# A change to a kernel

A Trainium2 kernel in raw Bass. Each change is traced through the code before it is run; then its result is given, and at the end why.

## The inputs

From the reference program:

~~~python
D_MODEL = 1024
BATCH = 1
SEQ = 512
DEPTH = 2
GRID_W = 64
CTX_LEN = 256
EPS = 1e-6
ROPE_BASE = 10000.0
HEAD_DIM = 64
SWA_HEADS = 6
SWA_KV_HEADS = 2
SWA_WINDOW = 128
SWA_BLOCK = 128
GDN_HEADS = 6
GDN_DK = 64
GDN_DV = 64
GDN_CONV = 5
GDN_CHUNK = 64
MLA_HEADS = 4
MLA_Q_RANK = 192
MLA_KV_RANK = 128
MLA_NOPE = 64
MLA_ROPE = 32
MLA_V = 64
MLA_BLOCK = 128
D_MIX = SWA_HEADS * HEAD_DIM + GDN_HEADS * GDN_DV + MLA_HEADS * MLA_V
GDN_QKV = 2 * GDN_HEADS * GDN_DK + GDN_HEADS * GDN_DV
PROJ_SPLITS = (SWA_HEADS * HEAD_DIM, SWA_KV_HEADS * HEAD_DIM, SWA_KV_HEADS * HEAD_DIM,
               GDN_QKV, GDN_HEADS * GDN_DV, 4 * GDN_HEADS,
               MLA_Q_RANK, MLA_KV_RANK, MLA_ROPE)
D_PROJ = sum(PROJ_SPLITS)
N_EXPERTS = 64
MOE_TOP_K = 8
MOE_GROUPS = 8
MOE_TOPK_GROUPS = 4
D_EXPERT = 256
D_SHARED = 256
ROUTED_SCALE = 2.5
MOE_BLOCK = 128
kernel_name = "hybrid_dit_hymba_swa_gdn_mla_moe"
~~~

The reference program's inputs, by name, type and shape:

~~~text
x: float32 [1, 512, 1024]
c: float32 [1, 1024]
ctx: float32 [1, 256, 1024]
c_ctx: float32 [1024]
ada_w: float32 [2, 1024, 6144]
ada_b: float32 [2, 6144]
mix_norm_pre: float32 [2, 1024]
mix_norm_post: float32 [2, 1024]
ffn_norm_pre: float32 [2, 1024]
ffn_norm_post: float32 [2, 1024]
w_in: float32 [2, 1024, 2552]
w_out: float32 [2, 1024, 1024]
swa_sink: float32 [2, 6]
gdn_conv_w: float32 [2, 5, 1152]
gdn_a_log: float32 [2, 2, 6]
gdn_dt_bias: float32 [2, 2, 6]
gdn_norm_w: float32 [2, 64]
mla_q_norm: float32 [2, 192]
mla_w_uq: float32 [2, 192, 384]
mla_kv_norm: float32 [2, 128]
mla_w_ukv: float32 [2, 128, 512]
router_w: float32 [2, 1024, 64]
router_bias: float32 [2, 64]
expert_w_gate: float32 [2, 64, 1024, 256]
expert_w_up: float32 [2, 64, 1024, 256]
expert_w_down: float32 [2, 64, 256, 1024]
shared_w_gate: float32 [2, 1024, 256]
shared_w_up: float32 [2, 1024, 256]
shared_w_down: float32 [2, 256, 1024]
~~~

## The kernel

This version passes the check below. Parts that the changes do not touch are left out, as marked.

~~~python
import numpy as np
import concourse.bass as bass
from concourse import mybir
from contextlib import ExitStack
F32 = mybir.dt.float32
I32 = mybir.dt.int32
ACT = mybir.ActivationFunctionType
ALU = mybir.AluOpType
AX = mybir.AxisListType
P = 128
D = 1024
DK = D // P
NLAYER = 2
SEQ, CTXN = 512, 256
NLT, NT = SEQ // P, (SEQ + CTXN) // P
NTOK = NT * P
# ... lines 17 to 19 left out
GH = 6
# ... lines 21 to 39 left out
NE, TOPK, DE = 64, 8, 256
# ... lines 41 to 45 left out
QUAD = 32
QUADS = P // QUAD
# ... lines 48 to 54 left out
    parts, at = {}, {}
# ... lines 56 to 98 left out
        at[k] = (n, n + v.shape[1])
# ... lines 100 to 106 left out
    at, n = {}, 0
    for k, w in COLS + ROWS:
        at[k] = (n, n + w)
# ... lines 110 to 113 left out
        self.eng, self.sem, self.n = eng, sem, 0
# ... lines 115 to 154 left out
ARENA_WORDS = 53208
WRING = 5
LOW = 3
WSLOT = DK * 2 * DE + 2 * D
# ... lines 159 to 161 left out
def build(nc, A, out):
# ... lines 163 to 168 left out
    h2_quads = h2_dram.rearrange("t (a n) -> (t a) n", a=QUADS)
# ... lines 170 to 174 left out
    with outer:
        arena = Arena(outer.enter_context(nc.sbuf_tensor("arena", [P, ARENA_WORDS], F32)), ARENA_WORDS)
        sbuf = arena.take
# ... lines 178 to 210 left out
        def phase_modulation(xt, x_in):
            NB = 4
            st, S = ExitStack(), Sems(nc, "mod")
            with st:
# ... lines 215 to 220 left out
                w_in = [S(f"w_in{r}") for r in range(NB)]
# ... lines 222 to 343 left out
                self.x_out, self.w_in = self.sems("x_out"), self.sems("w_in")
        def phase_front(l, nq, vb, featroom, lateroom, X, x_in, nxt):
            early, late = carve(featroom), carve(lateroom)
            xt, sq, hh = front_rows(featroom, l)
# ... lines 348 to 362 left out
            with st:
                hT = sbuf(st, "hT", [P, DK, NTOK])
# ... lines 365 to 386 left out
                w_in, up_in = [nxt.w_in if l and r == 0 else S(f"w_in{r}") for r in range(3)], S("up_in")
# ... lines 388 to 806 left out
        def phase_attention(l, nq, vb, sqT, skT, mqT, mkT, mv, cat):
# ... lines 808 to 818 left out
            NU = len(units)
# ... lines 820 to 994 left out
        def phase_gdn_prepare(l, vb, feat, gqT, gkT, U, WT, QT, IT, KO, gS):
# ... lines 996 to 998 left out
            GW = GH * CHUNK
            LAST = NLEV - 1
            with st:
                X = sbuf(st, "Xl", [P, 4, GW])
# ... lines 1003 to 1037 left out
                with nc.Block() as block:
# ... lines 1039 to 1223 left out
                    def _(dve):
# ... lines 1225 to 1246 left out
                        def mask(G, v):
                            for d in range(2):
# ... lines 1249 to 1251 left out
                                nc.vector.tensor_tensor(v6(X[:, c]), v6(psum[:, 4 + c, 0:GW]), b6(cst("level", lo, lo + CHUNK)), ALU.mult).then_inc(x_done[c], 1)
# ... lines 1253 to 1278 left out
        def load_cat(sp, i, ct, sz, c_in):
            for a, b in ((0, SWA_H * HD), ((SWA_H + GH) * HD, D)):
                sp.dma_start(ct[:, i % 2, a:b], cat_dram[i * P:(i + 1) * P, a:b]).then_inc(c_in[i % 2], 16)
            sp.dma_start(sz[:, i % 2], gate_dram[i * P:(i + 1) * P, :]).then_inc(c_in[i % 2], 16)
        def phase_gdn_scan(l, nq, U, WT, QT, IT, KO, gS, ob, wo, ct, sz, w_in, c_in):
# ... lines 1284 to 1293 left out
            with st:
# ... lines 1295 to 1303 left out
                with nc.Block() as block:
                    @block.sync
                    def _(sp):
                        for i in range(2):
                            load_cat(sp, i, ct, sz, c_in)
                            if i == 0:
                                sp.dma_start(wo[:, :, :], A["w_out"][l]).then_inc(w_in, 16)
                    @block.gpsimd
                    def _(pool):
                        nc.gpsimd.memset(state[:, :, :], 0.0).then_inc(zeroed, 1)
                        nc.gpsimd.memset(decayed[:, :, :], 0.0).then_inc(zeroed, 1)
                        for t in range(NSTEP):
# ... lines 1316 to 1322 left out
                            if t and wanted[t - 1] and second_visit(t - 1):
                                pool.wait_ge(dec_done, 2 * t)
                                pool.wait_ge(o_copied, 2 * n_out[t])
                                for d in range(2):
                                    i, r = orders[d][t - 1] // 2, orders[d][t - 1] % 2
                                    nc.gpsimd.tensor_tensor(ob[half(r), i], ob[half(r), i], late[half(r), t % 2], ALU.add).then_inc(added, 1)
# ... lines 1329 to 1331 left out
                        for d in range(2):
                            i, r = orders[d][NSTEP - 1] // 2, orders[d][NSTEP - 1] % 2
                            nc.gpsimd.tensor_tensor(ob[half(r), i], ob[half(r), i], late[half(r), NSTEP % 2], ALU.add).then_inc(added, 1)
# ... lines 1335 to 1402 left out
        def token_weights(ch, i, wk, route_keep):
            sel, wn, d8, big = route_keep
            V = nc.vector
            ch(V.tensor_tensor(big[:, :, :], sel[:, i].unsqueeze(1).to_broadcast([P, 8, NE]),
                               d8[:, i].unsqueeze(2).to_broadcast([P, 8, NE]), ALU.is_equal))
            ch(V.tensor_tensor(big[:, :, :], big[:, :, :], wn[:, i].unsqueeze(1).to_broadcast([P, 8, NE]), ALU.mult))
            ch(V.tensor_reduce(wk[:, i], big[:, :, :], AX.X, ALU.add))
# ... lines 1410 to 1416 stand in the diff
            NB, NU = n_blocks(nq), n_units(nq)
            NUC, NBC = NU + 2, NB + 2 * HALVES
            T_LATE, T_FREE, T_END = plan_at(nq)
            wo, rows, cT, ct = merge_room(W)
            kinds = [(2, "mix_post", False), (4, "ffn_pre", True), (3, None, False)]
            spreads = [(j, s) for s in range(2 if nq > NLT else 1) for j in range(3)]
# ... lines 1423 to 1433 stand in the diff
                su_ = sbuf(st, "ups", [P, 2, DE])
                hid = sbuf(st, "hids", [P, 2, DE])
                hTe = sbuf(st, "hTes", [P, 2, DE])
# ... lines 1437 to 1460 left out
                fifth = sbuf(st, "fifth", [1, NBC])
                sel, wn, d8, big = route_keep
                yb = hh
# ... lines 1464 to 1473 stand in the diff
                    S("ssy_done"), S("ms2"), S("p2"), S("x_ready"), S("ssx_done"), S("ms3"), S("p3"), S("h_ready"))
                turned_c, hT_ready, lg_prod, score_done, step, mh_set = (
                    S("turned_c"), S("hT_ready"), S("lg_prod"), S("score_done"), S("step"), S("mh_set"))
                gu_prod, silu_done, up_done, hid_ready, hid_turned, hTe_ready, dn_prod, yb_ready = (
                    S("gu_prod"), S("silu_done"), S("up_done"), S("hid_ready"), S("hid_turned"), S("hTe_ready"), S("dn_prod"), S("yb_ready"))
# ... lines 1479 to 1485 left out
                with nc.Block() as block:
                    @block.sync
                    def _(sp):
                        def load(i):
# ... lines 1490 to 1492 left out
                            if i >= 3:
                                sp.wait_ge(x_out[i % 3], 16 * (i // 3))
# ... lines 1495 to 1499 left out
                        sp.dma_start(wr[:, :, :], A["router"][l]).then_inc(wr_in, 16)
                        for i in range(2, nq):
                            load(i)
                            if i == 2:
                                sp.dma_start(w_gu[:, :, :], A["w_gu"][l * (NE + 1)]).then_inc(ws_in, 16)
# ... lines 1505 to 1521 stand in the diff
                        pool.wait_ge(mh_set, 1)
                        def power(wait, r, sem, i):
                            pool.wait_ge(wait, i + 1)
                            nc.gpsimd.tensor_tensor(r[:, i], r[:, i], mh[:, 0:r.shape[2]], ALU.pow).then_inc(sem, 1)
# ... lines 1526 to 1533 left out
                            pool.wait_ge(up_done, t + 1)
                            if t >= 2:
                                pool.wait_ge(hid_turned, t - 1)
                            nc.gpsimd.tensor_tensor(hid[:, t % 2], sg[:, t % 2], su_[:, t % 2], ALU.mult).then_inc(hid_ready, 1)
# ... lines 1538 to 1548 stand in the diff
                        def square_head(i):
                            if i >= 2:
                                act.wait_ge(ms1, i - 1)
                            nc.scalar.activation(sq[:, i % 2], ob[:, i], ACT.Square).then_inc(gate_done, 1)
# ... lines 1553 to 1562 left out
                        def square_x(i):
                            act.wait_ge(x_ready, i + 1)
                            act.dma_start(xres[i * P:(i + 1) * P, :], xt[i % 3]).then_inc(x_out[i % 3], 16)
                            nc.scalar.activation(tt[:, :], xt[i % 3], ACT.Square, accum_out=r3[:, i]).then_inc(ssx_done, 1)
                        def take_h(i):
                            act.wait_ge(turned_c, i + 1)
                            act.dma_start(h2_dram[i * P:(i + 1) * P, :], hh[:, i % 2]).then_inc(h_out[i % 2], 16)
                            nc.scalar.copy(two(hT[:, i]), psum[:, 6:8, :]).then_inc(hT_ready, 1)
# ... lines 1571 to 1573 left out
                        def gate_shared(t):
                            act.wait_ge(gu_prod, t + 1)
                            if t >= 2:
                                act.wait_ge(hid_ready, t - 1)
                            nc.scalar.activation(sg[:, t % 2], psum[:, 2 + t % 2, 0:DE], ACT.Silu).then_inc(silu_done, 1)
                            nc.scalar.copy(su_[:, t % 2], psum[:, 2 + t % 2, DE:2 * DE]).then_inc(up_done, 1)
                        def take_hidden(t):
                            act.wait_ge(hid_turned, t + 1)
                            if t >= 2:
                                act.wait_ge(dn_prod, t - 1)
                            nc.scalar.copy(hTe[:, t % 2], psum[:, 7, 0:DE]).then_inc(hTe_ready, 1)
                        def take_shared(t):
                            act.wait_ge(dn_prod, t + 1)
                            r = t % 2
                            if t < 2:
                                act.wait_ge(h_out[r], 16 * len(range(r, nq, 2)))
                            else:
                                act.wait_ge(y_out[r], 16 * (t // 2))
                            nc.scalar.copy(two(yb[:, r]), psum[:, 4:6, :]).then_inc(yb_ready, 1)
                            act.wait_ge(yb_ready, t + 1)
                            act.dma_start(y_dram[t * P:(t + 1) * P, :], yb[:, r]).then_inc(y_out[r], 16)
# ... lines 1595 to 1634 left out
                    def _(pe):
# ... lines 1636 to 1643 left out
                        def project(i):
                            if i == 0:
                                pe.wait_ge(w_in, 16)
# ... lines 1647 to 1664 left out
                        def logits(i):
                            if i == 0:
                                pe.wait_ge(wr_in, 16)
# ... lines 1668 to 1672 left out
                        def shared_in(t):
                            if t == 0:
                                pe.wait_ge(ws_in, 32)
# ... lines 1676 to 1682 left out
                            last.then_inc(gu_prod, 1)
# ... lines 1684 to 1691 left out
                        def shared_out(t):
# ... lines 1693 to 1699 left out
                            last.then_inc(dn_prod, 1)
                        def position(i):
                            for j in range(i + 1):
                                last = nc.tensor.matmul(psum[:, 0, i * NE:(i + 1) * NE], cst("before") if j == i else cst("ones"), M[:, j],
                                                        start=(j == 0), stop=(j == i))
# ... lines 1705 to 1729 left out
                        def deal_tokens():
                            pe.wait_ge(dealt_ready, 1)
                            for b in range(QUADS):
                                for a in range(QUADS):
                                    last = nc.tensor.matmul(psum[a * QUAD:(a + 1) * QUAD, 1, b * NU:(b + 1) * NU], cst("ident", b * QUAD, (b + 1) * QUAD),
                                                            tokf[:, :], start=True, stop=True)
                            last.then_inc(dealt, 1)
# ... lines 1737 to 1767 left out
                        for s in range(2, nq + 2):
                            if s < nq:
                                shared_in(s)
                            if s == 2:
# ... lines 1772 to 1783 stand in the diff
                        V = nc.vector
                        hv = lambda ap: ap.rearrange("p (h e) -> p h e", e=HD)
                        two = lambda ap: ap.rearrange("p (b n) -> p b n", b=2)
                        def gate(i):
                            dve.wait_ge(gate_done, i + 1)
                            ch(V.tensor_reduce(r1[:, i], hv(sq[:, i % 2]), AX.X, ALU.add))
                            V.tensor_scalar(r1[:, i], r1[:, i], 1.0 / HD, EPS, ALU.mult, ALU.add).then_inc(ms1, 1)
                            dve.wait_ge(c_in[i % 2], 48 * (i // 2) + 48)
# ... lines 1792 to 1796 left out
                        def residual(i):
# ... lines 1798 to 1808 left out
                            if i >= 2:
                                dve.wait_ge(turned_c, i - 1)
                                dve.wait_ge(h_out[i % 2], 16 * (i // 2))
                            ch(V.scalar_tensor_tensor(out=hh[:, i % 2], in0=xt[i % 3], scalar=r3[:, i],
                                                      in1=rows[:, 1, s], op0=ALU.mult, op1=ALU.mult))
                            V.tensor_tensor(hh[:, i % 2], hh[:, i % 2], rows[:, 2, s], ALU.add).then_inc(h_ready, 1)
                        def choose(i):
# ... lines 1816 to 1838 left out
                            V.tensor_scalar(M[:, i], wn[:, i], -2 * BIG, None, ALU.is_lt).then_inc(m_ready, 1)
# ... lines 1840 to 1886 left out
                        V.tensor_tensor(sel[:, :, :], pos, tmpe[:, :].unsqueeze(1).to_broadcast([P, nq, NE]), ALU.add).then_inc(pos_taken, 1)
# ... lines 1888 to 1905 left out
                        for r in range(3):
                            dve.wait_ge(x_out[r], 16 * len(range(r, nq, 3)))
                        for i in range(nq):
# ... lines 1909 to 1911 left out
                                            p8[:, i].unsqueeze(2).to_broadcast([P, TOPK, P]), ALU.is_equal)
                            V.tensor_tensor(bo[i % 2], cst("iota", 0, NU).unsqueeze(1).to_broadcast([P, TOPK, NU]),
                                            b8[:, i].unsqueeze(2).to_broadcast([P, TOPK, NU]), ALU.is_equal).then_inc(same_ready, 1)
# ... lines 1915 to 1920 stand in the diff
                        V.tensor_scalar(idx[:, 0:NU].rearrange("p u b -> p b u"), psum[:, 1, 0:QUADS * NU].rearrange("p (b u) -> p b u", b=QUADS),
                                        float(QUADS), cst("quad", 0, 1), ALU.mult, ALU.add).then_inc(idx_done, 1)
                        ch(V.memset(bf[:, NB:NBC], float(NE)))
# ... lines 1924 to 1930 left out
                        ch(V.scalar_tensor_tensor(out=bf[:, 0:NBC], in0=fifth[:, :], scalar=-float(WRING), in1=bf[:, 0:NBC], op0=ALU.mult, op1=ALU.add))
                        ch(V.tensor_scalar(bf[:, 0:NBC], bf[:, 0:NBC], float(WSLOT), None, ALU.mult))
                        ch(V.tensor_scalar(bf[:, T_FREE:T_FREE + NE], ends[0:1, :], HALVES - 1.0, None, ALU.add))
                        ch(V.tensor_scalar(bf[:, T_END - 1:T_END], ends[0:1, NE - 1:NE], -1.0, None, ALU.add))
# ... lines 1935 to 1947 stand in the diff
            with st:
                sbuf(st, "W_top", [P, (WRING - LOW - 1) * WSLOT], place=w0 + (LOW + 1) * WSLOT)
                GU, DN = DK * 2 * DE, 2 * D
                late_gu = sbuf(st, "late_gu", [P, GU])
                late_dn = sbuf(st, "late_dn", [P, DN])
                yb = [sbuf(st, f"yb{r}", [P, D]) for r in range(2)]
                sg = sbuf(st, "sg", [P, 2, DE])
# ... lines 1955 to 1961 stand in the diff
                gu_done, silu_done, hid_ready = S("gu_done"), S("silu_done"), S("hid_ready")
                hturned, hT_ready, left_done, yv_ready, ys_ready = S("hturned"), S("hT_ready"), S("left_done"), S("yv_ready"), S("ys_ready")
                stores_done = S("stores_done")
# ... lines 1965 to 1967 left out
                def slot(eng, u, h):
                    return eng.value_load(plan[0:1, bass.ds(HALVES * u + h, 1)], min_val=0, max_val=(WRING - 1) * WSLOT)
                def late_expert(eng, u):
                    return eng.value_load(plan[0:1, bass.ds(u + T_LATE, 1)], min_val=2, max_val=NE - 1)
# ... lines 1972 to 2007 stand in the diff
                            sp.dma_start(rows, source[0:nq * P, :].rearrange("(i p) d -> p i d", p=P)).then_inc(rows_in, 16)
                        sp.wait_ge(rows_in, 32)
# ... lines 2010 to 2022 stand in the diff
                            with pool.If(later > j):
                                gather(2 * j + 4)
                                gather(2 * j + 5)
                    @block.tensor
                    def _(pe):
                        half = lambda h: slice(h * BR, (h + 1) * BR)
                        rows_of = lambda k, h: slice(k * P + h * BR, k * P + (h + 1) * BR)
                        def gate_up(u, r, at):
                            pe.wait_ge(lg_ready, u + 1)
                            pe.wait_ge(xT_ready, u + 1)
# ... lines 2033 to 2039 left out
                            last.then_inc(gu_done, 1)
# ... lines 2041 to 2047 left out
                        def down(u, r, at):
                            pe.wait_ge(hT_ready, u + 1)
                            pe.wait_ge(ldn_ready, u + 1)
                            for n, bank, free, sem in ((0, LEFT, ys_ready, left_done), (1, RIGHT, yv_ready, units_done)):
                                if not (isinstance(u, int) and u == 0):
                                    pe.wait_ge(free, u)
                                for j in range(2):
                                    c = j * D + n * 512
                                    nc.tensor.matmul(psum[half(0), bank, :], hT[r][:, rows_of(j, 0)], W[:, bass.ds(at + GU + c, 512)],
                                                     start=(j == 0), stop=(j == 1))
# ... lines 2058 to 2066 stand in the diff
                        with pe.Fori(0, NU // 2 - 1) as i:
                            with pe.If(later > i):
                                at = [slot(pe, 2 * i + 1 + r, 0) for r in range(3)]
                                for r in range(2):
# ... lines 2071 to 2073 left out
                        for r in range(2):
                            pe.wait_ge(gathered[r], 16 * QUADS * later + 32 * QUADS)
# ... lines 2076 to 2078 left out
                    def _(act):
                        def gate(u, r):
                            act.wait_ge(gu_done, u + 1)
                            nc.scalar.activation(sg[:, r], psum[:, 2 + r, 0:DE], ACT.Silu).then_inc(silu_done, 1)
                        def send(u, r, n):
                            act.wait_ge(left_done, u + 1)
                            act.wait_ge(y_out[r], n)
                            nc.scalar.copy(yb[r][:, 0:512], psum[:, LEFT, :]).then_inc(ys_ready, 1)
                            act.wait_ge(ys_ready, u + 1)
# ... lines 2088 to 2099 stand in the diff
                        e, at = late_expert(act, 2), slot(act, 2, 1)
                        gate(1, 1)
                        copy_gu(e, at)
                        send(0, 0, 16)
                        with act.Fori(0, NU // 2 - 1) as i:
                            with act.If(later > i):
                                for r in range(2):
                                    e, at = late_expert(act, 2 * i + r + 3), slot(act, 2 * i + r + 3, 1)
                                    gate(2 * i + r + 2, r)
                                    copy_gu(e, at)
                                    send(2 * i + r + 1, 1 - r, 16 * i + 16 + 16 * r)
                        send(2 * later + 1, 1, 16 * later + 16)
                        for r in range(2):
                            act.wait_ge(y_out[r], 16 * later + 32)
                            nc.scalar.copy(sg[:, r, 0:2], yb[r][:, 0:2]).then_inc(stores_done, 1)
# ... lines 2115 to 2124 stand in the diff
                            nc.vector.tensor_tensor(hid[r][:, :], sg[:, r], psum[:, 2 + r, DE:2 * DE], ALU.mult).then_inc(hid_ready, 1)
                        def take_hidden(u, r):
                            dve.wait_ge(hturned, u + 1)
                            nc.vector.tensor_copy(hT[r][:, :], psum[:, 4, 0:DE]).then_inc(hT_ready, 1)
                        def take_x(u, r, n):
                            dve.wait_ge(gathered[r], n)
                            dve.wait_ge(gu_done, u - 1)
                            turn_rows(r, xg, xT).then_inc(xT_ready, 1)
                        def right(u, r, n):
                            dve.wait_ge(units_done, u + 1)
# ... lines 2135 to 2145 stand in the diff
                        take_hidden(0, 0)
                        take_x(2, 0, 2 * 16 * QUADS)
                        e, at = late_expert(dve, 2), slot(dve, 2, 1)
                        product(1, 1)
                        copy_gu(e, at)
                        right(0, 0, 16)
                        with dve.Fori(0, NU // 2 - 1) as i:
# ... lines 2153 to 2165 left out
        def phase_combine(l, nq, dest, wk, xs, ys, nxt):
            follow = (lambda i: 0 <= i < NLT) if nxt else (lambda i: False)
            NG = 2 * TOPK
# ... lines 2169 to 2172 left out
            with st:
# ... lines 2174 to 2187 left out
                hh = diag
                rs = sbuf(st, "rs3", [P, NT, 2])
                mh = sbuf(st, "mh5", [P, 1])
                gathered = [S(f"gathered{q}") for q in range(NG)]
                x_out = nxt.x_out if nxt else S("x_out")
# ... lines 2193 to 2196 left out
                with nc.Block() as block:
                    @block.sync
                    def _(sp):
                        for i in range(nq):
                            sp.wait_ge(x_ready, i + 1)
                            dst = out[0, i * P:(i + 1) * P, :] if last_layer else xres[i * P:(i + 1) * P, :]
                            sp.dma_start(dst, xnew(i)).then_inc(x_out, 16)
                            if nxt and i == NLT - 1:
                                sp.wait_ge(x_out, 16 * NLT)
                                sp.wait_ge(hx_ready, NLT - 1)
                                sp.dma_start(nxt.wt.rearrange("p (k n) -> p k n", n=384),
                                             A["w_gdn"][l + 1][:, :, 0:384]).then_inc(nxt.w_in, 16)
                        if not nxt:
                            sp.wait_ge(x_out, 16 * nq)
                    @block.gpsimd
                    def _(pool):
# ... lines 2213 to 2218 left out
                        for i in range(nq):
                            for k in range(TOPK):
# ... lines 2221 to 2224 left out
                                nc.gpsimd.indirect_dma_start(G[i % 2][:, k], None, y_dram,
                                                             bass.IndirectOffsetOnAxis(ap=dest[:, i, k:k + 1], axis=0)
                                                             ).then_inc(gathered[n % NG], 16)
# ... lines 2228 to 2239 left out
                    def _(act):
# ... lines 2241 to 2251 left out
                        def square_next(i):
# ... lines 2253 to 2255 left out
                            nc.scalar.activation(hh[:, i % 2], xs[:, i], ACT.Square, accum_out=hss[:, i:i + 1]).then_inc(sqx_done, 1)
                        def scale_next(i):
                            act.wait_ge(sqx_done, i + 1)
                            act.wait_ge(xr_done, i + 1)
                            nc.scalar.mul(hh[:, i % 2], xs[:, i], hss[:, i:i + 1]).then_inc(hx_ready, 1)
# ... lines 2261 to 2284 left out
                        if nxt:
                            act.wait_ge(hx_taken, NLT)
                    @block.tensor
                    def _(pe):
# ... lines 2289 to 2293 left out
                        for i in range(nq):
# ... lines 2295 to 2298 left out
                            for k in range(TOPK):
                                n = i * TOPK + k
                                pe.wait_ge(gathered[n % NG], 16 * (n // NG) + 16)
# ... lines 2302 to 2314 left out
                    def _(dve):
# ... lines 2316 to 2335 left out
                        def finish(i):
# ... lines 2337 to 2344 left out
                            nc.vector.tensor_tensor(xnew(i), xs[:, i], a, ALU.add).then_inc(x_ready, 1)
                            dve.wait_ge(x_ready, i + 1)
                        for i in range(nq):
                            for k in range(TOPK):
                                n = i * TOPK + k
                                dve.wait_ge(gathered[n % NG], 16 * (n // NG) + 16)
# ... lines 2351 to 2366 left out
        def mixer(l, nq, outer_st, nxt):
            keep, feats, att = ExitStack(), ExitStack(), ExitStack()
            with keep:
# ... lines 2370 to 2372 left out
                w0 = max(b for a, b in arena.used) + NT * GH * HD
                with feats:
                    featroom = sbuf(feats, "featroom", [P, ROOMS[0]])
                    if l == 0:
                        X = Sems(nc, "x")
                        x_in = [X(f"x_in{i}") for i in range(NT)]
                        phase_modulation(front_rows(featroom, l)[0], x_in)
                    else:
                        X, x_in = nxt.sems, None
# ... lines 2382 to 2391 left out
                ob = sbuf(outer_st, "ob", [P, NT, GH * HD])
                sbuf(outer_st, "W_low", [P, LOW * WSLOT], place=w0)
                sz = sbuf(outer_st, "sz", [P, 2, GH * HD])
                W = arena.tensor[0:P, w0:w0 + WRING * WSLOT]
                T = Sems(nc, f"ta{l}")
                w_in, c_in = T("w_in"), [T("c_in0"), T("c_in1")]
# ... lines 2398 to 2401 left out
        def run_all():
            nxt = None
            for l in range(NLAYER):
                nq = NT if l < NLAYER - 1 else NLT
                moe = ExitStack()
                with moe:
                    dest = sbuf(moe, "dest", [P, nq, TOPK], I32)
                    wk = sbuf(moe, "wk", [P, nq, TOPK])
                    with ExitStack() as ring:
                        with ExitStack() as st:
                            ob, W, w0, sz, w_in, c_in, T = mixer(l, nq, ring, nxt)
                            above = carve(sbuf(ring, "above", [P, 2 * D + plan_at(nq)[2] + (n_units(nq) + 2) * QUADS + (2 * nq + 8) * NE], place=w0 + WRING * WSLOT))
                            xT = above(2, D)
                            idx = above((n_units(nq) + 2) * QUADS).bitcast(I32).rearrange("p (u b) -> p u b", b=QUADS)
                            plan = above(plan_at(nq)[2])[0:1].bitcast(I32)
                            sel, wn, big = above(nq, NE), above(nq, NE), above(8, NE)
                            d8 = sbuf(ring, "d8", [P, nq, 8])
                            xg = ob.rearrange("p i n -> p (i n)")[:, 0:2 * D].rearrange("p (r b n) -> p r b n", r=2, b=QUADS)
# ... lines 2420 to 2430 stand in the diff
                    with ExitStack() as turned_st:
                        nxt = Next(turned_st, w0 + WSLOT) if l < NLAYER - 1 else None
                        phase_combine(l, nq, dest, wk, xs, ys, nxt)
# ... lines 2434 to 2440 left out
    I = {k: _np.asarray(v) for k, v in inputs.items()}
# ... lines 2442 to 2484 left out
~~~

## The check

Each version is built for the chip and then run in the instruction-level simulator with its race detector on. The run must end, and the outputs must be finite and agree with the reference within bounds. A version can fail by a data race, a semaphore race, a deadlock, NaN or inf, wrong values, a read of memory that it has not written, or a refusal by the build. The simulator fills memory that was never written with NaN and refuses most reads of bytes that still belong to an earlier tile.

## Change 1, to the kernel above

~~~diff
--- before.py
+++ after.py
@@ -1410,7 +1410,7 @@
         def turn_rows(r, xg, xT):
             return nc.vector.transpose(xT[:, r].rearrange("p (c b t) -> p b c t", b=QUADS, t=QUAD),
                                        xg[:, r].rearrange("p b (c j) -> p b c j", j=QUAD))
-        def phase_tail(l, nq, ob, W, dest, wk, idx, plan, route_keep, xg, gathered, xT, xT_ready, sz, w_in, c_in, T):
+        def phase_tail(l, nq, ob, W, w0, dest, wk, idx, plan, route_keep, xg, gathered, xT, xT_ready, g_in, d_in, y_out, sz, w_in, c_in, T):
             st, S = ExitStack(), Sems(nc, f"tl{l}")
             S.all.extend(T.all)
             GW = GH * HD
@@ -1423,11 +1423,11 @@
             w_gu = W[:, 3 * WSLOT:3 * WSLOT + DK * 2 * DE].rearrange("p (k n) -> p k n", n=2 * DE)
             w_dn = W[:, 3 * WSLOT + DK * 2 * DE:4 * WSLOT].rearrange("p (k n) -> p k n", n=D)
             with st:
+                hT = sbuf(st, "hT2", [P, NT, D], place=w0 + (LOW + 1) * WSLOT)
                 wr = sbuf(st, "wr", [P, DK, NE])
                 xt = [xT[:, 0], xT[:, 1], sbuf(st, "xt2", [P, D])]
                 tt = sbuf(st, "tt", [P, D])
                 hh = sbuf(st, "hh2", [P, 2, D])
-                hT = sbuf(st, "hT2", [P, nq, D])
                 sq = sbuf(st, "sqm", [P, 2, GW])
                 col = sbuf(st, "col", [P, 3, 2, DK])
                 sg = sbuf(st, "sgs", [P, 2, DE])
@@ -1464,10 +1464,10 @@
                 po = xT.rearrange("p r (k n) -> p r k n", k=TOPK)
                 bo = [ap[:, 0:TOPK * NU].rearrange("p (k n) -> p k n", n=NU) for ap in (xt[2], tt)]
                 SLOTS = {s: (2 * (s - 3), 2 * (s - 3) + 1) for s in range(3, 3 + nq // 2)}
-                wr_in, ws_in, e_in = S("wr_in"), S("ws_in"), S("e_in")
+                wr_in, ws_in = S("wr_in"), S("ws_in")
                 diag_ready, spread_done, row_copied = S("diag_ready"), S("spread_done"), S("row_copied")
                 x_in = [S(f"x_in{r}") for r in range(3)]
-                x_out, h_out, y_out = [S(f"x_out{r}") for r in range(3)], [S("h_out0"), S("h_out1")], [S("y_out0"), S("y_out1")]
+                x_out, h_out = [S(f"x_out{r}") for r in range(3)], [S("h_out0"), S("h_out1")]
                 gate_done, ms1, p1, cat_ready, turned_a, cT_ready, y_prod = (
                     S("gate_done"), S("ms1"), S("p1"), S("cat_ready"), S("turned_a"), S("cT_ready"), S("y_prod"))
                 ssy_done, ms2, p2, x_ready, ssx_done, ms3, p3, h_ready = (
@@ -1505,17 +1505,29 @@
                                 sp.dma_start(w_dn[:, :, :], A["w_dn"][l * (NE + 1)]).then_inc(ws_in, 16)
                         sp.wait_ge(y_prod, nq)
                         sp.wait_ge(h_ready, nq)
-                        for e in range(3):
+                        def load_gu(e):
+                            if e >= 2:
+                                sp.wait_ge(g_in[e % 2], 16 * (e // 2))
                             sp.dma_start(W[:, e * WSLOT:e * WSLOT + DK * 2 * DE],
-                                         A["w_gu"][l * (NE + 1) + 1 + e].rearrange("p k n -> p (k n)")).then_inc(e_in, 16)
+                                         A["w_gu"][l * (NE + 1) + 1 + e].rearrange("p k n -> p (k n)")).then_inc(g_in[e % 2], 16)
+                        def load_dn(e):
+                            if e >= 2:
+                                sp.wait_ge(d_in[e % 2], 16 * (e // 2))
                             sp.dma_start(W[:, e * WSLOT + DK * 2 * DE:(e + 1) * WSLOT],
-                                         A["w_dn"][l * (NE + 1) + 1 + e].rearrange("p k n -> p (k n)")).then_inc(e_in, 16)
+                                         A["w_dn"][l * (NE + 1) + 1 + e].rearrange("p k n -> p (k n)")).then_inc(d_in[e % 2], 16)
+                        for e in range(LOW):
+                            load_gu(e)
+                            load_dn(e)
+                        sp.wait_ge(gu_prod, nq)
+                        load_gu(LOW)
+                        load_gu(LOW + 1)
+                        sp.wait_ge(dn_prod, nq)
+                        load_dn(LOW)
+                        load_dn(LOW + 1)
                         for r in range(3):
                             sp.wait_ge(x_out[r], 16 * len(range(r, nq, 3)))
                         for r in range(2):
                             sp.wait_ge(h_out[r], 16 * len(range(r, nq, 2)))
-                            sp.wait_ge(y_out[r], 16 * len(range(r, nq, 2)))
-                        sp.wait_ge(e_in, 96)
                     @block.gpsimd
                     def _(pool):
                         nc.gpsimd.memset(mh[:, :], -0.5).then_inc(mh_set, 1)
@@ -1538,11 +1550,10 @@
                         for r in range(2):
                             pool.wait_ge(h_out[r], 16 * len(range(r, nq, 2)))
                         pool.wait_ge(idx_done, 1)
-                        for u in range(2):
-                            for b in range(QUADS):
-                                nc.gpsimd.indirect_dma_start(xg[:, u, b], None, h2_quads,
-                                                             bass.IndirectOffsetOnAxis(ap=idx[:, u, b:b + 1], axis=0)
-                                                             ).then_inc(gathered[u], 16)
+                        for b in range(QUADS):
+                            nc.gpsimd.indirect_dma_start(xg[:, 0, b], None, h2_quads,
+                                                         bass.IndirectOffsetOnAxis(ap=idx[:, 0, b:b + 1], axis=0)
+                                                         ).then_inc(gathered[0], 16)
                     @block.scalar
                     def _(act):
                         two = lambda ap: ap.rearrange("p (b n) -> p b n", b=2)
@@ -1772,12 +1783,13 @@
                                 ends_column()
                             if s == 3:
                                 block_experts()
+                            if s == max(SLOTS) + 1:
+                                deal_tokens()
                             shared_out(s - 2)
                             for i in SLOTS.get(s, ()):
                                 slot_tokens(i)
                             if s - 1 < nq:
                                 shared_turn(s - 1)
-                        deal_tokens()
                     @block.vector
                     def _(dve):
                         ch = Chain(dve, step)
@@ -1915,6 +1927,8 @@
                         ch(V.memset(idx[:, NU:NUC], 0))
                         dve.wait_ge(be_done, 1)
                         ch(V.tensor_scalar(bf[:, 0:NB], psum[0:1, 1, 0:NB], 1.0, float(NE), ALU.add, ALU.min))
+                        for i in range(NLT, nq):
+                            token_weights(ch, i, wk, route_keep)
                         dve.wait_ge(hot_used, nq)
                         V.tensor_copy(tokf[:, :], psum[:, 0, 0:NU]).then_inc(dealt_ready, 1)
                         dve.wait_ge(dealt, 1)
@@ -1935,13 +1949,10 @@
                         ch(V.tensor_copy(plan[:, 0:T_END], bf[:, :]))
                         ch(V.tensor_scalar(plan[:, T_FREE:T_FREE + NE], plan[:, T_FREE:T_FREE + NE], 1, None, ALU.logical_shift_right))
                         ch(V.tensor_scalar(plan[:, T_END - 1:T_END], plan[:, T_END - 1:T_END], 2, None, ALU.logical_shift_right))
-                        for i in range(NLT, nq):
-                            token_weights(ch, i, wk, route_keep)
-                        for u in range(2):
-                            dve.wait_ge(gathered[u], 16 * QUADS)
-                            turn_rows(u, xg, xT).then_inc(xT_ready, 1)
+                        dve.wait_ge(gathered[0], 16 * QUADS)
+                        turn_rows(0, xg, xT).then_inc(xT_ready, 1)
                 S.end()
-        def phase_experts(l, nq, W, w0, idx, plan, xs, ys, wk, route_keep, xg, gathered, xT, xT_ready, sz, spare):
+        def phase_experts(l, nq, W, w0, idx, plan, xs, ys, wk, route_keep, xg, gathered, xT, xT_ready, g_in, d_in, shared_out, sz, spare):
             NB, NU = n_blocks(nq), n_units(nq)
             T_LATE, T_FREE, T_END = plan_at(nq)
             st, S = ExitStack(), Sems(nc, f"ex{l}")
@@ -1955,7 +1966,6 @@
                 carved = carve(sz.rearrange("p r n -> p (r n)"))
                 hid = [carved(DE) for r in range(2)]
                 hT = [carved(DE), spare]
-                g_in, d_in = [S("g_even"), S("g_odd")], [S("d_even"), S("d_odd")]
                 y_out = [S("y_out0"), S("y_out1")]
                 step = S("step")
                 units_done = S("units_done")
@@ -1972,36 +1982,35 @@
                 def wait_weights(eng, sems, e):
                     eng.wait_ge(sems[0], ((e >> 1) << 4) + 16)
                     eng.wait_ge(sems[1], ((e + 1) >> 1) << 4)
+                def first_weights(eng, sems):
+                    eng.wait_ge(sems[0], 16)
+                    eng.wait_ge(sems[1], 16)
                 def later_pairs(eng):
                     return eng.value_load(plan[0:1, T_END - 1:T_END], min_val=NE // 4 - 1, max_val=NU // 2 - 1)
                 with nc.Block() as block:
                     @block.sync
                     def _(sp):
-                        for sem in (g_in, d_in):
-                            sp.sem_inc(sem[0], 32)
-                            sp.sem_inc(sem[1], 16)
                         free = {}
                         def load_gu(e):
-                            if e >= WRING:
-                                free[e] = sp.value_load(plan[0:1, T_FREE + e - WRING:T_FREE + e - WRING + 1], min_val=1, max_val=NU)
-                                sp.wait_ge(gu_done, free[e])
+                            free[e] = sp.value_load(plan[0:1, T_FREE + e - WRING:T_FREE + e - WRING + 1], min_val=1, max_val=NU)
+                            sp.wait_ge(gu_done, free[e])
                             sp.wait_ge(g_in[e % 2], 16 * (e // 2))
                             at = e % WRING * WSLOT
                             sp.dma_start(W[:, at:at + GU], A["w_gu"][l * (NE + 1) + 1 + e].rearrange("p k n -> p (k n)")).then_inc(g_in[e % 2], 16)
                         def load_dn(e):
-                            if e >= WRING:
-                                sp.wait_ge(units_done, free[e])
+                            sp.wait_ge(units_done, free[e])
                             sp.wait_ge(d_in[e % 2], 16 * (e // 2))
                             at = e % WRING * WSLOT + GU
                             sp.dma_start(W[:, at:at + DN], A["w_dn"][l * (NE + 1) + 1 + e].rearrange("p k n -> p (k n)")).then_inc(d_in[e % 2], 16)
-                        load_gu(3)
-                        for e in range(3, NE):
+                        load_gu(WRING)
+                        for e in range(WRING, NE):
                             if e + 1 < NE:
                                 load_gu(e + 1)
                             load_dn(e)
                         for r in range(2):
                             sp.wait_ge(g_in[r], 16 * (NE // 2))
                             sp.wait_ge(d_in[r], 16 * (NE // 2))
+                            sp.wait_ge(shared_out[r], 16 * len(range(r, nq, 2)))
                         for r, (rows, source) in enumerate(((ys, y_dram), (xs, xres))):
                             e = NE - WRING + r + 1
                             sp.wait_ge(units_done, sp.value_load(plan[0:1, T_FREE + e:T_FREE + e + 1], min_val=1, max_val=NU))
@@ -2010,13 +2019,15 @@
                         sp.wait_ge(stores_done, 2)
                     @block.gpsimd
                     def _(pool):
-                        later = later_pairs(pool)
                         def gather(u):
-                            pool.wait_ge(xT_ready, u - 1)
+                            if u >= 2:
+                                pool.wait_ge(xT_ready, u - 1)
                             for b in range(QUADS):
                                 nc.gpsimd.indirect_dma_start(xg[:, u % 2, b], None, h2_quads,
                                                              bass.IndirectOffsetOnAxis(ap=idx[:, u, b:b + 1], axis=0)
                                                              ).then_inc(gathered[u % 2], 16)
+                        gather(1)
+                        later = later_pairs(pool)
                         gather(2)
                         gather(3)
                         for j in range(NU // 2 - 1):
@@ -2058,9 +2069,9 @@
                                     last = nc.tensor.matmul(psum[half(1), bank, :], hT[r][:, rows_of(j, 1)], late_dn[:, c:c + 512],
                                                             start=(j == 0), stop=(j == 1))
                                 last.then_inc(sem, 1)
-                        later = later_pairs(pe)
                         first = [slot(pe, u, 0) for u in range(2)]
                         gate_up(0, 0, first[0])
+                        later = later_pairs(pe)
                         turn_hidden(0, 0)
                         gate_up(1, 1, first[1])
                         down(0, 0, first[0])
@@ -2088,12 +2099,15 @@
                             act.wait_ge(yv_ready, u + 1)
                             act.dma_start(y_dram[bass.ds(u * P + nq * P, P), :], yb[r][:, :]).then_inc(y_out[r], 16)
                         def copy_gu(e, at):
-                            wait_weights(act, g_in, e)
+                            if e is None:
+                                first_weights(act, g_in)
+                            else:
+                                wait_weights(act, g_in, e)
                             nc.scalar.copy(late_gu[:, GU // 2:GU], W[:, bass.ds(at + GU // 2, GU // 2)]).then_inc(lu_ready, 1)
+                        copy_gu(None, slot(act, 0, 1))
                         for r in range(2):
                             nc.scalar.activation(yb[r][:, 0:2], cst("ones", 0, 2), ACT.Copy).then_inc(y_out[r], 16)
                         later = later_pairs(act)
-                        copy_gu(late_expert(act, 0), slot(act, 0, 1))
                         e, at = late_expert(act, 1), slot(act, 1, 1)
                         gate(0, 0)
                         copy_gu(e, at)
@@ -2115,10 +2129,16 @@
                     @block.vector
                     def _(dve):
                         def copy_gu(e, at):
-                            wait_weights(dve, g_in, e)
+                            if e is None:
+                                first_weights(dve, g_in)
+                            else:
+                                wait_weights(dve, g_in, e)
                             nc.vector.tensor_copy(late_gu[:, 0:GU // 2], W[:, bass.ds(at, GU // 2)]).then_inc(lg_ready, 1)
                         def copy_dn(e, at):
-                            wait_weights(dve, d_in, e)
+                            if e is None:
+                                first_weights(dve, d_in)
+                            else:
+                                wait_weights(dve, d_in, e)
                             nc.vector.tensor_copy(late_dn[:, :], W[:, bass.ds(at + GU, DN)]).then_inc(ldn_ready, 1)
                         def product(u, r):
                             dve.wait_ge(silu_done, u + 1)
@@ -2135,11 +2155,14 @@
                             dve.wait_ge(y_out[r], n)
                             nc.vector.tensor_copy(yb[r][:, 512:D], psum[:, RIGHT, :]).then_inc(yv_ready, 1)
                         ch = Chain(dve, step)
+                        at = slot(dve, 0, 1)
+                        copy_gu(None, at)
                         later = later_pairs(dve)
-                        copy_gu(late_expert(dve, 0), slot(dve, 0, 1))
+                        copy_dn(None, at)
+                        dve.wait_ge(gathered[1], 16 * QUADS)
+                        turn_rows(1, xg, xT).then_inc(xT_ready, 1)
                         for i in range(NLT):
                             token_weights(ch, i, wk, route_keep)
-                        copy_dn(late_expert(dve, 0), slot(dve, 0, 1))
                         e, at = late_expert(dve, 1), slot(dve, 1, 1)
                         product(0, 0)
                         copy_gu(e, at)
@@ -2420,11 +2443,13 @@
                             X = Sems(nc, f"xg{l}")
                             xT_ready = X("xT_ready")
                             gathered = [X("gathered0"), X("gathered1")]
-                            phase_tail(l, nq, ob, W, dest, wk, idx, plan, (sel, wn, d8, big), xg, gathered, xT, xT_ready,
-                                       sz, w_in, c_in, T)
+                            g_in, d_in = [X("g_even"), X("g_odd")], [X("d_even"), X("d_odd")]
+                            shared_out = [X("shared_out0"), X("shared_out1")]
+                            phase_tail(l, nq, ob, W, w0, dest, wk, idx, plan, (sel, wn, d8, big), xg, gathered, xT, xT_ready,
+                                       g_in, d_in, shared_out, sz, w_in, c_in, T)
                         ys, xs = [W[:, r * WSLOT:r * WSLOT + nq * D].rearrange("p (i d) -> p i d", d=D) for r in range(2)]
                         phase_experts(l, nq, W, w0, idx, plan, xs, ys, wk, (sel, wn, d8, big), xg, gathered, xT, xT_ready,
-                                      sz, ob.rearrange("p i n -> p (i n)")[:, 2 * D:2 * D + DE])
+                                      g_in, d_in, shared_out, sz, ob.rearrange("p i n -> p (i n)")[:, 2 * D:2 * D + DE])
                         X.end()
                     sbuf(moe, "ys", [P, nq * D], place=w0)
                     sbuf(moe, "xs", [P, nq * D], place=w0 + WSLOT)
~~~

### Trace

1. The diff, in order.
- phase_tail takes `w0`, `g_in`, `d_in` and `y_out`. `hT2` becomes `[P, NT, D]` at `w0 + (LOW + 1) * WSLOT`. Local `e_in` and `y_out` go.
- Tail SP loads experts 0 to 4 on the parity semaphores. Its waits on `y_out` and `e_in` go.
- Tail Pool gathers unit 0 only. `deal_tokens` moves to `s == max(SLOTS) + 1`.
- Tail DVE runs `token_weights` for i from NLT earlier and turns row set 0 only.
- Experts drop `sem_inc`, start loads at expert 5 and wait `shared_out` before reading ys. Pool gathers unit 1 there.
- Experts use `first_weights` for unit 0, reorder `later_pairs`, and turn row set 1 on DVE.
- run_all makes the four new semaphores under X and passes `shared_out` as tail's `y_out`.

2. Placement. WSLOT = 8*2*256 + 2*1024 = 6144 words; NT*D = 6*1024 = 6144. hT2 covers ring slot 4 exactly and `above` begins at `w0 + WRING * WSLOT`. Experts already place W_top there while the ring's tiles live, so those tiles do not use slot 4. In layer 0 hT2 keeps its old size; layer 1 grows by 2048 words while other nq-sized tiles shrink. The fit rule is in unprinted Arena lines, so a total cannot be formed. No refusal appears.

3. Do loads into slots 3 and 4 strike live data? Slot 3 holds `w_gu` and `w_dn`. `load_gu(3)` follows `sp.wait_ge(gu_prod, nq)`, when every shared gate/up product is complete. `load_gu(4)` writes hT words 0 to 4095, and `load_dn(4)` words 4096 to 6143, after `dn_prod` = nq. The readers of hT are logits and shared_in on PE. The Trainium skill's TensorE page says matmuls start and complete in program order, so the last shared_in's increment covers earlier ones. The two waits close this for the printed readers.

4. Semaphore counts. g_in[0] gets experts 0, 2, 4; g_in[1] gets 1, 3. `load_gu(2)` waits g_in[0] >= 16, `load_gu(3)` g_in[1] >= 16, `load_gu(4)` g_in[0] >= 32. So one load per semaphore is in flight. Experts' `load_gu(5)` waits 16*(5//2) = 32 on g_in[1], reached by 1 and 3. A middle one, e = 32, waits 256. Finally each parity reaches 16*32 = 512, the value SP waits for. d_in has the same arithmetic. No wait can be filled by mixed loads.

5. Is `first_weights` enough for unit 0? It waits 16 and 16, thus experts 0 and 1. The later-pairs minimum NE//4 - 1 = 15 means at least 32 units, or 64 half blocks, consistent with one block per expert at least. Half blocks 0 and 1 then belong to expert 0 or 1. Unit 1 uses `wait_weights`; e = 2 waits 32 and 16, e = 3 waits 32 and 32, covering experts up to e. The shorter wait is sufficient under that plan.

6. Does moving `deal_tokens` block? For nq = 6, SLOTS has keys 3, 4, 5, so it runs at s = 6 of 2..7; for nq = 4, at s = 5, the last. PE waits `dealt_ready`, which DVE gives after `hot_used` nq; slots 0 to nq-1 were issued by s = max(SLOTS). DVE's preceding read of bank 1 into `bf` is chained before `dealt_ready`, so bank 1 is free to overwrite. Four groups of NU columns are at most 320 for NU = 80. Later shared work uses banks 2 to 7. No cycle and no bank clash.

7. Gathers. Tail unit 0 fills gathered[0] to 64 and DVE raises xT_ready to 1. Experts' `gather(1)` fills the other xg half; DVE waits gathered[1] >= 64 and raises xT_ready to 2. `gather(2)` waits 1, `gather(3)` waits 2, the middle `gather(20)` waits 19. PE's unit 1 waits 2. DVE's turn precedes its `product(0, 0)` and needs only Pool, so it cannot deadlock. The po operands in xT were read by slot_tokens before `dealt`.

8. The early `token_weights` reads sel, wn and d8 and uses big. `pos_taken` precedes it and the chain orders its three operations. The omitted DVE lines do not show another writer of sel after this point.

9. The removed waits. Formerly tail SP held phase end with `sp.wait_ge(y_out[r], 16 * len(range(r, nq, 2)))`: 48 each in layer 0. What did these protect besides y_dram? `take_shared(t)` copies to `yb[:, r]` and issues `act.dma_start(y_dram[...], yb[:, r]).then_inc(y_out[r], 16)`, and tail has `yb = hh`, a tile of tail's own stack. For t = 4 and t = 5 the in-loop waits are y_out >= 32, covering t = 2 and t = 3 only. So the stores of t = 4 and 5 may still be reading hh when `with st` frees it. Other tail SP waits are `x_out`, `h_out`, `gu_prod`, `dn_prod`; none follows these stores. The later store does not start before dn_prod = 6.

10. Is there a wait before the bytes are reused? In experts `shared_out` is waited only by SP, after all weight loads. Meanwhile ACT writes `late_gu[:, GU // 2:GU]`, then `yb[r][:, 0:2]`, and DVE writes late_gu and late_dn. Their waits are g_in, d_in and compute semaphores. ACT issued the stores, but issuing is not completion: the skill's DMA page says the full semaphore count is what shows landed data. The weight semaphores count other transfers and say nothing about them.

11. Do the tiles meet? With the ring's tiles unchanged, tail takes wr 512, xt2 1024, tt 1024, then hh 2048: 2560 to 4608 from the first gap under a lowest-fit rule. Experts take late_gu 4096, late_dn 2048, two yb of 1024, sg 512. From the same gap late_gu covers 0 to 4096 and meets hh at 2560. The Arena rule and act's last tail lines are left out, so exact addresses and a possible wait there stay unproved. Outside W both phases share the same leftover room, about 15,000 words less constants, so disjoint layouts would be fortunate.

12. Counts, ring loads, unit 0 waits and PSUM use hold. The weak place is the lifetime of hh: the last two shared-expert stores are unordered with the expert phase's first writes to recycled arena words. The store must read each word before late_gu or its neighbours replace it, with no semaphore between. The forecast is a data race, moderated by the unprinted allocator and ACT lines.

Verdict before the run: it fails with a data race (chance of passing: 36 in 100).

### Result

The version failed with a data race.

~~~text
RaceCondition: Single-core race (core 0)
WRITE(arena) without proper synchronization with prior op READ(arena) that updates xg0_shared_out0 to 48, but this WRITE only waited on xg0_shared_out0 >= 32 since its last clear or decrement (114 increments before that are not counted). The prior op is SDMA packets on HWDGE queue of Activation (qActDynamicHW) engines 0,1,2,3,4,5,6,7,8,9,10,11,12,13,14,15 (#16 on engine 0).
Prior Instruction I-8313 : ACT DMACopy wait:S[tl0_yb_ready]>=5 out=[dt.float32@y_slots_set+524288:[[1024, 128], [1, 1024]]] in=[dt.float32@arena_set+44862:[[53208, 128], [1, 1024]]] queue=qActDynamicHW mode=Copy oob_is_err=True cce_op=AluOpType.bypass single_packet=False ant_dge_precooked=True  update:S[xg0_shared_out0]+=16
Current Instruction I-12152 : ACT TensorCopy out=[dt.float32@arena_set+44350:[[53208, 128], [1, 2048]]] in=[dt.float32@arena_set:R[Activation_tmp_12157][[53208, 128], [1, 2048]]]  update:S[ex0_lu_ready]++1
~~~

## Trying a fix

Step 11, with steps 9 and 10, found this: I-8313 stores hh from 44862 while I-12152 writes `late_gu` from 44350, over 2048 words. ACT waited for 32 of `xg0_shared_out0`'s 48. Both engines filling recycled rows, ACT and DVE, need full waits.

~~~diff
--- before.py
+++ after.py
@@ -2105,4 +2105,6 @@
                                 wait_weights(act, g_in, e)
                             nc.scalar.copy(late_gu[:, GU // 2:GU], W[:, bass.ds(at + GU // 2, GU // 2)]).then_inc(lu_ready, 1)
+                        for r in range(2):
+                            act.wait_ge(shared_out[r], 16 * len(range(r, nq, 2)))
                         copy_gu(None, slot(act, 0, 1))
                         for r in range(2):
@@ -2156,4 +2158,6 @@
                             nc.vector.tensor_copy(yb[r][:, 512:D], psum[:, RIGHT, :]).then_inc(yv_ready, 1)
                         ch = Chain(dve, step)
+                        for r in range(2):
+                            dve.wait_ge(shared_out[r], 16 * len(range(r, nq, 2)))
                         at = slot(dve, 0, 1)
                         copy_gu(None, at)
~~~

The waits ask for 48 per parity in layer 0 and 32 in layer 1, exactly what the stores issued in the tail supply, so none can block. They precede every ACT and DVE write to recycled words. Pool and SP write only `xg` and the ring there, so their early work stays. No space is added. What remains is a second fault hidden behind this one, such as the weight loads now in flight across the phases. Chance of passing: 80 in 100.

The patched version passed the check.

The pass confirms that the two waits close the race; the patched version was not run on a chip. The patch cures the fault and keeps the stores under the phase change. The second hunk holds DVE earlier than this fault needs: in the reported layout DVE's half of `late_gu` ends at 44350, below `hh`, so DVE's wait could stand before `copy_dn(None, at)`. That placement was not run. No run tested either hunk alone.

## Why change 1 failed

Before the change the tail's SP waits `sp.wait_ge(y_out[r], 16 * len(range(r, nq, 2)))` held the phase open until the shared stores had finished reading `yb = hh`. The deciding rule is from the Trainium skill's page on DMA: data movement is complete only at the full semaphore count, and issuing the store from ACT does not put ACT's later writes after the store's reads. A chip can therefore store overwritten words to `y_dram`; that outcome is not run.

The trace in hindsight. Steps 9 to 11 decided it, and the cause is the reported one. Step 11's offset is confirmed: 512 + 1024 + 1024 = 2560, and 44862 - 2560 = 42302, where the upper half of `late_gu`, at 44350, puts its start.

Step 1, "the four new semaphores": `run_all` makes six under `X`, two each for `g_in`, `d_in` and `shared_out`. Step 9, "covering t = 2 and t = 3 only": 32 on each semaphore covers t = 0 and 2, or t = 1 and 3. Step 9, "Other tail SP waits are `x_out`, `h_out`, `gu_prod`, `dn_prod`": SP also waits `turned_a`, `ssx_done`, `y_prod`, `h_ready`, `g_in` and `d_in`.

Step 11's first-gap rule, its 15,000 words, step 5's expert claim and step 6's NU = 80 rested on unprinted lines. The result settles the address overlap and the missing ACT wait; the patched version's pass shows no further fault under the simulator.

To carry over. When a change moves a DMA completion wait out of a phase, find the SBUF tile that the DMA reads as well as its DRAM target, and check that every first rewrite of those released words is ordered after the DMA's read, for example by the writing engine's own wait for the full count or through another engine that waited.
